# A change to a kernel

A Trainium2 kernel in Tile. Each change is traced through the code before it is run; then its result is given, and at the end why.

## The inputs

From the reference program:

~~~python
D_MODEL = 1024
BATCH = 1
SEQ = 1024
DEPTH = 2
N_MIXERS = 2
RMS_EPS = 1e-6
LN_EPS = 1e-5
GMLP_EXPAND = 2
GMLP_WIDTH = GMLP_EXPAND * D_MODEL
GMLP_CHUNK = 128
GMLP_GROUPS = 8
GMLP_GROUP_WIDTH = GMLP_WIDTH // GMLP_GROUPS
HEAD_DIM = 64
HEADS_PER_GROUP = D_MODEL // HEAD_DIM
DILATED_GROUPS = ((128, 1), (512, 4), (2048, 16))
N_DIL_GROUPS = len(DILATED_GROUPS)
ATTN_WIDTH = HEADS_PER_GROUP * HEAD_DIM
ATTN_BLOCK = 128
ROPE_THETA = 10000.0
N_A_LAYERS = (DEPTH + 1) // 2
N_B_LAYERS = DEPTH // 2
kernel_name = "hybrid_gmlp_dilated_attn_trunk"
_drawn_inputs = setup_inputs
def setup_inputs(seed: int = 0) -> dict:
    key = jax.random.key(seed)
    ks = jax.random.split(key, 12)
    D = D_MODEL
    x = jax.random.normal(ks[0], (BATCH, SEQ, D), jnp.float32)
    norm_pre = 1.0 + 0.05 * jax.random.normal(ks[1], (DEPTH, D), jnp.float32)
    norm_post = 1.0 + 0.05 * jax.random.normal(ks[2], (DEPTH, D), jnp.float32)
    a_w_in = jax.random.normal(ks[3], (N_A_LAYERS, D, 3 * GMLP_WIDTH), jnp.float32) * D ** -0.5
    a_ln_g = 1.0 + 0.05 * jax.random.normal(ks[4], (N_A_LAYERS, GMLP_WIDTH), jnp.float32)
    a_ln_b = 0.02 * jax.random.normal(ks[5], (N_A_LAYERS, GMLP_WIDTH), jnp.float32)
    a_w_s = jax.random.normal(ks[6], (N_A_LAYERS, GMLP_GROUPS, GMLP_CHUNK, GMLP_CHUNK), jnp.float32) * GMLP_CHUNK ** -0.5
    a_b_s = 1.0 + 0.1 * jax.random.normal(ks[7], (N_A_LAYERS, GMLP_GROUPS, GMLP_CHUNK), jnp.float32)
    a_w_out = jax.random.normal(ks[8], (N_A_LAYERS, GMLP_WIDTH, D), jnp.float32) * GMLP_WIDTH ** -0.5
    b_w_in = jax.random.normal(ks[9], (N_B_LAYERS, D, N_DIL_GROUPS * 3 * ATTN_WIDTH + ATTN_WIDTH), jnp.float32) * D ** -0.5
    b_w_out = jax.random.normal(ks[10], (N_B_LAYERS, ATTN_WIDTH, D), jnp.float32) * ATTN_WIDTH ** -0.5
    return {"x": x, "norm_pre": norm_pre, "norm_post": norm_post,
            "a_w_in": a_w_in, "a_ln_g": a_ln_g, "a_ln_b": a_ln_b, "a_w_s": a_w_s,
            "a_b_s": a_b_s, "a_w_out": a_w_out, "b_w_in": b_w_in, "b_w_out": b_w_out}
def setup_inputs(seed=0):
    import zlib
    import numpy as np
    out = dict(_drawn_inputs(seed))
    spreads = {}
    factors = {'a_ln_b': 5.168}
    for name, (base, spread) in spreads.items():
        noise = np.random.default_rng([zlib.crc32(name.encode()), seed]).standard_normal(out[name].shape)
        drawn = base * np.exp(spread * noise) if base else spread * noise
        out[name] = __import__('jax').numpy.asarray(drawn.astype(out[name].dtype))
    for name, factor in factors.items():
        out[name] = (out[name] * factor).astype(out[name].dtype)
    return out
~~~

## The kernel

This version passes the check below.

~~~python
from collections import deque
from contextlib import ExitStack
import concourse.bass as bass
import concourse.tile as tile
from concourse import mybir
from concourse._compat import with_exitstack
from concourse.masks import make_identity
F32 = mybir.dt.float32
F32R = mybir.dt.float32r
AF = mybir.ActivationFunctionType
ALU = mybir.AluOpType
P = 128
T = 1024
D = 1024
NT = T // P
NK = D // P
GW = 2048
NG = 8
HD = 64
DILS = (1, 4, 8)
RATE = 0.55
WAIT = 8
RMS_EPS = 1e-6
LN_EPS = 1e-5
@with_exitstack
def trunk_kernel(
    ctx: ExitStack,
    tc: tile.TileContext,
    x: bass.AP,
    gpre: bass.AP,
    gpost: bass.AP,
    wv: bass.AP,
    wuz: bass.AP,
    lng: bass.AP,
    lnb: bass.AP,
    wst: bass.AP,
    bsp: bass.AP,
    woa: bass.AP,
    wb: bass.AP,
    wob: bass.AP,
    cosd: bass.AP,
    sind: bass.AP,
    maskd: bass.AP,
    mask2d: bass.AP,
    out: bass.AP,
):
    nc = tc.nc
    const = ctx.enter_context(tc.tile_pool(name="const", bufs=1))
    hpool = ctx.enter_context(tc.tile_pool(name="hpool", bufs=1))
    wp = ctx.enter_context(tc.tile_pool(name="wp", bufs=1))
    dram = ctx.enter_context(tc.tile_pool(name="dram", bufs=1, space=bass.MemoryType.DRAM))
    ps = ctx.enter_context(tc.tile_pool(name="ps", bufs=1, space=bass.MemoryType.PSUM))
    ident = const.tile([P, P], F32, name="ident")
    make_identity(nc, ident)
    nhalf = const.tile([P, 8], F32, name="nhalf")
    nc.vector.memset(nhalf, -0.5)
    x1d = dram.tile([T, D], F32, name="x1d")
    vd = [dram.tile([T, 256], F32, name=f"vd{g}") for g in range(NG)]
    yad = [dram.tile([P, T], F32, name=f"yad{c}") for c in range(16)]
    ybd = [dram.tile([P, T], F32, name=f"ybd{c}") for c in range(6)]
    od = [[dram.tile([3, T, 132], F32, name=f"od{q}_{pr}") for pr in range(2)] for q in range(4)]
    PSB = {"mm": 4, "s": 2, "t": 2}
    def psum(tag, shape, name):
        return ps.tile(shape, F32, tag=tag, bufs=PSB[tag], name=name)
    def mm3(pso, l_hi, l_lo, r_hi, r_lo, start, stop):
        nc.tensor.matmul(out=pso, lhsT=l_hi, rhs=r_hi, start=start, stop=False)
        nc.tensor.matmul(out=pso, lhsT=l_hi, rhs=r_lo, start=False, stop=False)
        nc.tensor.matmul(out=pso, lhsT=l_lo, rhs=r_hi, start=False, stop=stop)
    def add(out, a, b, eng=None):
        (eng or nc.vector).tensor_tensor(out=out, in0=a, in1=b, op=ALU.add)
    def sub(out, a, b, eng=None):
        (eng or nc.vector).tensor_tensor(out=out, in0=a, in1=b, op=ALU.subtract)
    def mul(out, a, b, eng=None):
        (eng or nc.vector).tensor_tensor(out=out, in0=a, in1=b, op=ALU.mult)
    def split(hi, lo, src):
        nc.scalar.copy(out=hi, in_=src)
        sub(lo, src, hi.bitcast(F32))
    def rstd_of(pool, sq, name):
        ms = pool.tile([P, 1], F32, tag="ms", name=f"ms_{name}", bufs=4)
        add(ms, sq[:, 0:1], sq[:, 1:2])
        nc.vector.tensor_scalar(out=ms, in0=ms, scalar1=1.0 / D, scalar2=RMS_EPS, op0=ALU.mult, op1=ALU.add)
        r = pool.tile([P, 1], F32, tag="rstd", name=f"rstd_{name}", bufs=4)
        nc.gpsimd.tensor_tensor(out=r, in0=ms, in1=nhalf[:, 0:1], op=ALU.pow)
        return r
    def squares(pool, sq, dh, src, name):
        junk = pool.tile([P, 512], F32, tag="junk", bufs=1, name=f"jk_{name}_{dh}")
        nc.scalar.activation(out=junk, in_=src, func=AF.Square, accum_out=sq[:, dh:dh + 1])
    def new_ops(name):
        his, los = {}, {}
        for i in range(1, 8):
            his[i] = hpool.tile([P, 4, 512], F32R, tag=f"ohi{i}", name=f"{name}_hi{i}")
            los[i] = hpool.tile([P, 4, 512], F32R, tag=f"olo{i}", name=f"{name}_lo{i}")
        return his, los
    flip = [0]
    def put_op(ops, i, a, t, name):
        flip[0] ^= 1
        pt = psum("s" if flip[0] else "t", [P, 4, P], f"pt_{name}_{i}")
        for j in range(4):
            nc.tensor.transpose(out=pt[:, j, :], in_=a[:, j * P:(j + 1) * P], identity=ident)
        split(ops[0][i][:, :, t * P:(t + 1) * P], ops[1][i][:, :, t * P:(t + 1) * P], pt)
    def put_top(ops, h0, t, name):
        put_op(ops, 1, h0[:, 0:512], t, name)
        put_op(ops, 2, h0[:, 512:1024], t, name)
    def put_rest(pool, ops, h0, h1, t, name):
        s = pool.tile([P, 4, 512], F32, tag="sums", bufs=1, name=f"sums_{name}")
        add(s[:, 0], h1[:, 0:512], h1[:, 512:1024])
        sub(s[:, 1], s[:, 0], h0[:, 0:512], nc.gpsimd)
        sub(s[:, 2], h0[:, 0:512], h1[:, 0:512], nc.gpsimd)
        sub(s[:, 3], h0[:, 512:1024], s[:, 1], nc.gpsimd)
        for i, a in ((4, h1[:, 512:1024]), (5, s[:, 0]), (6, s[:, 1]), (7, s[:, 2]), (3, s[:, 3])):
            put_op(ops, i, a, t, name)
    def norm_rows(pool, h, xt, gb, name):
        sq = pool.tile([P, 2], F32, tag="sqn", name=f"sqn_{name}", bufs=4)
        for dh in range(2):
            squares(pool, sq, dh, xt[:, dh * 512:dh * 512 + 512], name)
        r = rstd_of(pool, sq, name)
        nc.vector.scalar_tensor_tensor(out=h, in0=xt, scalar=r, in1=gb, op0=ALU.mult, op1=ALU.mult)
    def wtile(pool, tag, shape, dt, name):
        return pool.tile(shape, dt, tag=tag, bufs=WBUF[id(pool)][tag], name=name)
    WBUF = {id(wp): {"wraw": 5, "wt": 3, "whi": 4, "wlo": 4}}
    NORMAL = (1, 6, 2, 7, 5, 4, 3)
    EARLY = (1, 2, 4, 5, 6, 7, 3)
    def wprep(pool, src, shape, order, name):
        b = []
        for j in range(4):
            w = wtile(pool, "wraw", shape, F32, f"wb{j}_{name}")
            nc.sync.dma_start(out=w, in_=src(j))
            b.append(w)
        b11, b12, b21, b22 = b
        t1, t2, t4 = (wtile(pool, "wt", shape, F32, f"wt{j}_{name}") for j in (1, 2, 4))
        sub(t1, b12, b11, nc.gpsimd)
        sub(t2, b22, t1, nc.gpsimd)
        sub(b12, b22, b12, nc.gpsimd)
        sub(t4, b21, t2, nc.gpsimd)
        raws = {1: b11, 6: t2, 2: b21, 7: b12, 5: t1, 4: t4, 3: b22}
        def get(i):
            hi = wtile(pool, "whi", shape, F32R, f"whi{i}_{name}")
            lo = wtile(pool, "wlo", shape, F32R, f"wlo{i}_{name}")
            split(hi, lo, raws[i])
            return hi, lo
        return {i: get(i) for i in order}
    def seven(product, order, tags, NH, new, out, name, consume):
        J = range(NH)
        n = 0
        ms = {}
        def news(nm):
            return [new(f"{nm}_{j}_{name}") for j in J]
        for i in order:
            p = [psum(tags[n % 4], [P, 512], f"p{i}{j}_{name}") for j in J]
            n += 1
            yield from product(i, p)
            early = order is EARLY
            if i == 1:
                m1 = news("m1")
                for j in J:
                    nc.scalar.copy(out=m1[j], in_=p[j])
            elif i == 2:
                c = out(0, 0) or (news("c11") if early else m1)
                for j in J:
                    add(c[j], p[j], m1[j])
                consume(0, 0, c)
            elif i == 6:
                u2 = m1 if early else news("u2")
                for j in J:
                    add(u2[j], p[j], m1[j])
                if early:
                    u4 = news("u4")
                    for j in J:
                        add(u4[j], u2[j], m5[j], nc.gpsimd)
            elif i == 7:
                u3 = u2 if early else news("u3")
                for j in J:
                    add(u3[j], p[j], u2[j])
                if early:
                    for j in J:
                        add(m5[j], u3[j], m5[j], nc.gpsimd)
                        add(m4[j], u3[j], m4[j], nc.gpsimd)
                    consume(1, 1, m5)
                    consume(1, 0, m4)
            elif i == 5:
                m5 = out(1, 1) or news("m5")
                for j in J:
                    nc.scalar.copy(out=m5[j], in_=p[j])
                if not early:
                    u4 = u2
                    for j in J:
                        add(u4[j], u2[j], m5[j], nc.gpsimd)
                        add(m5[j], u3[j], m5[j], nc.gpsimd)
                    consume(1, 1, m5)
            elif i == 4:
                if early:
                    m4 = out(1, 0) or news("m4")
                    for j in J:
                        nc.scalar.copy(out=m4[j], in_=p[j])
                else:
                    c = out(1, 0) or u3
                    for j in J:
                        add(c[j], p[j], u3[j])
                    consume(1, 0, c)
            else:
                c = out(0, 1) or u4
                for j in J:
                    add(c[j], p[j], u4[j])
                consume(0, 1, c)
    def proj_t(src, ops, new, name, consume, out=lambda th, ct: None, order=NORMAL):
        w = wprep(wp, lambda j: src[:, j], [P, 4, P], order, name)
        def product(i, pp):
            whi, wlo = w[i]
            for k in range(4):
                mm3(pp[0], whi[:, k, :], wlo[:, k, :], ops[0][i][:, k, :], ops[1][i][:, k, :], k == 0, k == 3)
                yield
        def outs(th, ct):
            o = out(th, ct)
            return None if o is None else [o]
        yield from seven(product, order, ("mm",) * 4, 1, new, outs, name, lambda th, ct, a: consume(th, ct, a[0]))
    def run(gen):
        for _ in gen:
            pass
    actx = ExitStack()
    stp = actx.enter_context(tc.tile_pool(name="stp", bufs=1, reuse_waits="tile"))
    stats = stp.tile([P, NT, NG, 6], F32, name="stats")
    mv = stp.tile([P, NT, 2], F32, name="mv")
    lrs = stp.tile([P, NT], F32, name="lrs")
    lms = stp.tile([P, NT], F32, name="lms")
    WK = 6
    aops = new_ops("a")
    with ExitStack() as vctx:
        vp = vctx.enter_context(tc.tile_pool(name="vp", bufs=1, reuse_waits="tile"))
        WBUF[id(vp)] = {"wraw": 4, "wt": 3, "whi": 2, "wlo": 2}
        sp = vctx.enter_context(tc.tile_pool(name="sp", bufs=1, reuse_waits="tile"))
        g0b = sp.tile([P, D], F32, name="g0b")
        hh = {}
        for t in (0, 1, 2, 3, 4, 5, 6, 7):
            xt = sp.tile([P, D], F32, tag="wk", bufs=WK, name=f"x_{t}")
            nc.sync.dma_start(out=xt, in_=x[t * P:(t + 1) * P, :])
            if t == 0:
                nc.sync.dma_start(out=g0b, in_=gpre[0].partition_broadcast(P))
            norm_rows(sp, xt, xt, g0b, f"a{t}")
            hh[t] = xt
            if t < 4:
                put_top(aops, hh[t], t, f"a{t}")
            else:
                put_rest(sp, aops, hh[t - 4], hh[t], t - 4, f"a{t - 4}")
        for cv in range(4):
            order = EARLY if cv == 0 else NORMAL
            wk = [wprep(pool, lambda j, kh=kh: wv[cv, kh, :, j], [P, 2, 256], order, f"v{cv}{kh}") for kh, pool in enumerate((wp, vp))]
            def product(i, pp):
                for j in range(2):
                    for jj in range(2):
                        ts = slice((2 * j + jj) * P, (2 * j + jj + 1) * P)
                        for k in range(4):
                            whi, wlo = wk[k // 2][i]
                            mm3(pp[j][:, jj * 256:jj * 256 + 256], aops[0][i][:, k, ts], aops[1][i][:, k, ts], whi[:, k % 2, :], wlo[:, k % 2, :], k == 0, k == 3)
                        yield
            def newv(n):
                return vp.tile([P, 512], F32, tag="vu", bufs=8, name=f"v_{n}")
            def consume(th, nh, aps):
                g = 2 * cv + nh
                for j in range(2):
                    o = aps[j]
                    nc.scalar.activation(out=o, in_=o, func=AF.Gelu)
                    for jj in range(2):
                        t = 4 * th + 2 * j + jj
                        nc.vector.bn_stats(out=stats[:, t, g, :], in_=o[:, jj * 256:jj * 256 + 256])
                    r0 = (4 * th + 2 * j) * P
                    nc.sync.dma_start(out=vd[g][r0:r0 + 2 * P, :].rearrange("(b p) c -> p b c", p=P), in_=o.rearrange("p (b c) -> p b c", c=256))
            run(seven(product, order, ("mm", "mm", "s", "t"), 2, newv, lambda th, nh: None, f"v{cv}", consume))
    for t in range(NT):
        nc.vector.bn_aggr(out=mv[:, t, :], in_=stats[:, t, :, :])
    nc.vector.tensor_scalar(out=lms, in0=mv[:, :, 1], scalar1=LN_EPS, scalar2=None, op0=ALU.add)
    nc.gpsimd.tensor_tensor(out=lrs, in0=lms, in1=nhalf, op=ALU.pow)
    yp = actx.enter_context(tc.tile_pool(name="yp", bufs=1, reuse_waits="tile"))
    with ExitStack() as uctx:
        ap = uctx.enter_context(tc.tile_pool(name="ap", bufs=1, reuse_waits="tile"))
        for g in range(NG):
            def newa(n):
                return ap.tile([P, 512], F32, tag="u", bufs=13, name=f"a_{n}")
            v = ap.tile([P, NT, 256], F32, tag="v", bufs=2, name=f"v{g}")
            nc.sync.dma_start(out=v, in_=vd[g].rearrange("(b p) c -> p b c", p=P))
            lgb = ap.tile([P, 256], F32, tag="lgb", bufs=2, name=f"lgb{g}")
            lbb = ap.tile([P, 256], F32, tag="lbb", bufs=2, name=f"lbb{g}")
            nc.sync.dma_start(out=lgb, in_=lng[g].partition_broadcast(P))
            nc.sync.dma_start(out=lbb, in_=lnb[g].partition_broadcast(P))
            ws = ap.tile([P, P], F32, tag="ws", bufs=2, name=f"ws{g}")
            nc.sync.dma_start(out=ws, in_=wst[g])
            nc.gpsimd.affine_select(out=ws, in_=ws, pattern=[[1, P]], compare_op=ALU.is_ge, fill=0.0, base=0, channel_multiplier=-1)
            bb = ap.tile([P, P], F32, tag="bb", bufs=2, name=f"bb{g}")
            nc.sync.dma_start(out=bb, in_=bsp[g].partition_broadcast(P))
            us = {}
            def u_out(th, ct, o):
                nc.scalar.activation(out=o, in_=o, func=AF.Gelu)
                us[th, ct] = o
            run(proj_t(wuz[2 * g], aops, newa, f"u{g}", u_out))
            for t in range(NT):
                nc.vector.tensor_scalar(out=v[:, t, :], in0=v[:, t, :], scalar1=mv[:, t, 0:1], scalar2=lrs[:, t:t + 1], op0=ALU.subtract, op1=ALU.mult)
            mul(v, v, lgb.unsqueeze(1).broadcast_to([P, NT, 256]))
            add(v, v, lbb.unsqueeze(1).broadcast_to([P, NT, 256]))
            def z_out(th, ct, sz):
                nc.scalar.activation(out=sz, in_=sz, func=AF.Silu)
                psv = psum("s", [P, 4, P], f"psv_{g}_{ct}_{th}")
                for j in range(4):
                    nc.tensor.matmul(out=psv[:, j, :], lhsT=v[:, 4 * th + j, ct * P:ct * P + P], rhs=ws, start=True, stop=True)
                sv = newa(f"sv_{g}_{ct}_{th}")
                add(sv.rearrange("p (n t) -> p n t", t=P), psv, bb.unsqueeze(1).broadcast_to([P, 4, P]))
                mul(sz, sz, us[th, ct], nc.gpsimd)
                mul(sv, sv, sz)
                nc.sync.dma_start(out=yad[2 * g + ct][:, th * 512:th * 512 + 512], in_=sv)
            run(proj_t(wuz[2 * g + 1], aops, newa, f"z{g}", z_out))
    WK = 9
    bops = new_ops("b")
    with ExitStack() as octx:
        op = octx.enter_context(tc.tile_pool(name="op", bufs=1, reuse_waits="tile"))
        gpb = op.tile([P, D], F32, name="gpb")
        nc.sync.dma_start(out=gpb, in_=gpost[0].partition_broadcast(P))
        g1b = op.tile([P, D], F32, name="g1b")
        nc.sync.dma_start(out=g1b, in_=gpre[1].partition_broadcast(P))
        yts, sq2, hs = {}, {}, {}
        def wout_unit(tiles, dh):
            nm = f"{dh}_{tiles[0]}_{len(tiles)}"
            ds_ = slice(dh * 512, dh * 512 + 512)
            nt = len(tiles) // 2
            po = {}
            for t in tiles:
                po[t] = psum("mm", [P, 512], f"po_{dh}_{t}")
                if t not in yts:
                    yts[t] = op.tile([P, D], F32, tag="wk", bufs=WK, name=f"yt_{t}")
                    sq2[t] = op.tile([P, 2], F32, tag="sq2", bufs=8, name=f"sq2_{t}")
            for c in range(16):
                wr = wtile(wp, "wraw", [P, 512], F32, f"wr_{nm}_{c}")
                nc.sync.dma_start(out=wr, in_=woa[c, dh])
                oh = wtile(wp, "whi", [P, 512], F32R, f"oh_{nm}_{c}")
                ol = wtile(wp, "wlo", [P, 512], F32R, f"ol_{nm}_{c}")
                split(oh, ol, wr)
                yr = yp.tile([P, 2, nt, P], F32, tag="yr", bufs=4, name=f"yr_{nm}_{c}")
                t0 = tiles[0] * P
                nc.sync.dma_start(out=yr.rearrange("p h n t -> p h (n t)"), in_=yad[c].rearrange("p (h t) -> p h t", h=2)[:, :, t0:t0 + nt * P])
                yh = yp.tile([P, 2 * nt, P], F32R, tag="yh", bufs=3, name=f"yh_{nm}_{c}")
                yl = yp.tile([P, 2 * nt, P], F32R, tag="yl", bufs=3, name=f"yl_{nm}_{c}")
                split(yh, yl, yr.rearrange("p h n t -> p (h n) t"))
                for n, t in enumerate(tiles):
                    mm3(po[t], yh[:, n, :], yl[:, n, :], oh, ol, c == 0, c == 15)
            for t in tiles:
                nc.vector.tensor_copy(out=yts[t][:, ds_], in_=po[t])
                squares(op, sq2[t], dh, po[t], f"o{t}")
        def post(t):
            r = rstd_of(op, sq2[t], f"pa_{t}")
            xt = op.tile([P, D], F32, tag="wk", bufs=WK, name=f"xr_{t}")
            nc.sync.dma_start(out=xt, in_=x[t * P:(t + 1) * P, :])
            nc.vector.scalar_tensor_tensor(out=yts[t], in0=yts[t], scalar=r, in1=gpb, op0=ALU.mult, op1=ALU.mult)
            add(xt, xt, yts[t])
            nc.sync.dma_start(out=x1d[t * P:(t + 1) * P, :], in_=xt)
            norm_rows(op, yts[t], xt, g1b, f"b{t}")
            hs[t] = yts[t]
            if t < 4:
                put_top(bops, hs[t], t, f"b{t}")
            else:
                put_rest(op, bops, hs[t - 4], hs[t], t - 4, f"b{t - 4}")
        wout_unit((0, 1, 4, 5), 0)
        wout_unit((0, 1, 4, 5), 1)
        for t in (0, 4, 1, 5):
            post(t)
        wout_unit((2, 3, 6, 7), 0)
        wout_unit((2, 6), 1)
        post(2)
        post(6)
        wout_unit((3, 7), 1)
        post(3)
        post(7)
    actx.close()
    bctx = ExitStack()
    bp = bctx.enter_context(tc.tile_pool(name="bp", bufs=1, reuse_waits="tile"))
    def toks(a, g, b0, nb):
        if g == 0:
            return a[:, b0 * P:(b0 + nb) * P]
        if g == 1:
            n = b0 % 2
            return a.rearrange("p (l r) -> p r l", r=4)[:, b0 // 2, n * P:(n + nb) * P]
        return a.rearrange("p (l r) -> p r l", r=8)[:, b0, :]
    cos_t = bp.tile([P, T], F32, name="cos_t")
    sin_t = bp.tile([P, T], F32, name="sin_t")
    mask = bp.tile([P, 256], F32, name="mask")
    mask2 = bp.tile([P, P], F32, name="mask2")
    nc.sync.dma_start(out=cos_t, in_=cosd)
    nc.sync.dma_start(out=sin_t, in_=sind)
    nc.sync.dma_start(out=mask, in_=maskd)
    nc.sync.dma_start(out=mask2, in_=mask2d)
    def newb(n):
        return bp.tile([P, 512], F32, tag="u", bufs=10, name=f"b_{n}")
    def qk_tile(n):
        return bp.tile([P, T], F32, tag="qk", bufs=5, name=n)
    VS, QK, SZ = {}, {}, {}
    YL = {}
    def v_chunk(q, g, order=NORMAL):
        vts = [qk_tile(f"vt_{q}_{g}_{pr}") for pr in range(2)]
        yield from proj_t(wb[q * 10 + g * 3], bops, newb, f"bv{q}{g}", lambda th, ct, o: None,
                          lambda th, ct: vts[ct][:, th * 512:th * 512 + 512], order)
        for pr in range(2):
            V = bp.tile([P, 8, 2, 65], F32, tag="V", bufs=3, name=f"V_{q}_{g}_{pr}")
            nc.gpsimd.memset(V[:, :, :, 64:65], 1.0)
            for b4 in range(2):
                pt = psum("t", [P, 4, P], f"pvt_{q}_{g}_{pr}_{b4}")
                for j in range(4):
                    nc.tensor.transpose(out=pt[:, j, :], in_=toks(vts[pr], g, 4 * b4 + j, 1), identity=ident)
                nc.scalar.copy(out=V[:, 4 * b4:4 * b4 + 4, :, 0:64], in_=pt.rearrange("p j (h d) -> p j h d", d=64))
                yield
            VS[q, g, pr] = V
    def qk_chunk(q, g, pr):
        nm = f"{q}_{g}_{pr}"
        Qt = qk_tile(f"Q_{nm}")
        Kt = qk_tile(f"K_{nm}")
        got = {}
        def qk_out(th, xy, a):
            ts = slice(th * 512, th * 512 + 512)
            c = newb(f"c{xy}{th}_{nm}")
            mul(c, a, cos_t[:, ts])
            mul(a, a, sin_t[:, ts])
            got[th, xy] = (c, a)
            if (th, 1 - xy) not in got:
                return
            xc, xs = got[th, 0]
            yc, ys = got[th, 1]
            sub(xc, xc, ys)
            add(yc, yc, xs)
            for i, (dst, o) in enumerate(((Qt, 0), (Qt, 64), (Kt, 0), (Kt, 64))):
                nc.sync.dma_start(out=dst[o:o + 32, ts], in_=xc[32 * i:32 * i + 32, :])
                nc.sync.dma_start(out=dst[o + 32:o + 64, ts], in_=yc[32 * i:32 * i + 32, :])
        yield from proj_t(wb[q * 10 + g * 3 + 1 + pr], bops, newb, f"bqk{nm}", qk_out)
        QK[q, g, pr] = (Qt, Kt)
    def z_chunk(q):
        def z_out(th, ct, o):
            nc.scalar.activation(out=o, in_=o, func=AF.Silu)
            SZ[q, th, ct] = o
        yield from proj_t(wb[q * 10 + 9], bops, newb, f"bz{q}", z_out)
    def attention(q, g, pr):
        nm = f"{q}_{g}_{pr}"
        V = VS[q, g, pr]
        Qt, Kt = QK[q, g, pr]
        its = [(b4, b2, hh) for b4 in range(2) for b2 in range(2) for hh in range(2)]
        Ot, S, PTs = {}, {}, {}
        def prev_of(b):
            return (g == 0 and b > 0) or (g == 1 and b % 2 == 1)
        def scores(it):
            b4, b2, hh = it
            nn = f"{nm}_{b4}_{b2}_{hh}"
            hs_ = slice(64 * hh, 64 * hh + 64)
            if b4 not in Ot:
                Ot[b4] = bp.tile([P, 4, 2, 66], F32, tag="O", bufs=2, name=f"O_{nm}_{b4}")
            O = Ot[b4]
            pss = psum("s", [P, 2, 256], f"s_{nn}")
            St = bp.tile([P, 2, 256], F32, tag="St", bufs=2, name=f"St_{nn}")
            S[it] = St
            for j in range(2):
                bl = 2 * b2 + j
                b = 4 * b4 + bl
                prev = prev_of(b)
                o0 = 0 if prev else P
                nc.tensor.matmul(out=pss[:, j, o0:256], lhsT=toks(Qt[hs_, :], g, b, 1), rhs=toks(Kt[hs_, :], g, b - prev, 1 + prev), start=True, stop=True)
            for j in range(2):
                bl = 2 * b2 + j
                o0 = 0 if prev_of(4 * b4 + bl) else P
                mk = mask[:, o0:256] if g < 2 else mask2
                nc.vector.tensor_tensor_reduce(
                    out=St[:, j, o0:256], in0=pss[:, j, o0:256], in1=mk, scale=-0.125, scalar=3.0e38,
                    op0=ALU.add, op1=ALU.min, accum_out=O[:, bl, hh, 65:66])
                nc.scalar.activation(out=St[:, j, o0:256], in_=St[:, j, o0:256], func=AF.Exp, scale=-1.0, bias=O[:, bl, hh, 65:66])
        def transp(it):
            b4, b2, hh = it
            nn = f"{nm}_{b4}_{b2}_{hh}"
            St = S.pop(it)
            pT = psum("t", [P, 4, P], f"pT_{nn}")
            PT = bp.tile([P, 4, P], F32, tag="PT", bufs=2, name=f"PT_{nn}")
            PTs[it] = PT
            which = []
            for j in range(2):
                for kk in range(2):
                    if kk == 0 and not prev_of(4 * b4 + 2 * b2 + j):
                        continue
                    which.append(2 * j + kk)
                    nc.tensor.transpose(out=pT[:, 2 * j + kk, :], in_=St[:, j, kk * P:(kk + 1) * P], identity=ident)
            if which == [1, 3]:
                nc.scalar.copy(out=PT.rearrange("p (j k) i -> p j k i", k=2)[:, :, 1], in_=pT.rearrange("p (j k) i -> p j k i", k=2)[:, :, 1])
            else:
                nc.scalar.copy(out=PT[:, which[0]:4], in_=pT[:, which[0]:4])
        def values(it):
            b4, b2, hh = it
            nn = f"{nm}_{b4}_{b2}_{hh}"
            PT = PTs.pop(it)
            po = psum("t", [P, 2, 65], f"po_{nn}")
            for j in range(2):
                b = 4 * b4 + 2 * b2 + j
                prev = prev_of(b)
                if prev:
                    nc.tensor.matmul(out=po[:, j, :], lhsT=PT[:, 2 * j, :], rhs=V[:, b - 1, hh, :], start=True, stop=False)
                nc.tensor.matmul(out=po[:, j, :], lhsT=PT[:, 2 * j + 1, :], rhs=V[:, b, hh, :], start=not prev, stop=True)
            O = Ot[b4]
            nc.vector.tensor_copy(out=O[:, 2 * b2:2 * b2 + 2, hh, 0:65], in_=po)
            if (b2, hh) != (1, 1):
                return
            dv = od[q][pr][g]
            ov = O.rearrange("p b h w -> p b (h w)")
            if g == 0:
                nc.sync.dma_start(out=dv.rearrange("(b i) w -> i b w", i=P)[:, 4 * b4:4 * b4 + 4, :], in_=ov)
            elif g == 1:
                d4 = dv.rearrange("(n i r) w -> i r n w", i=P, r=4)
                o4 = ov.rearrange("p (r n) w -> p r n w", n=2)
                for n in range(2):
                    nc.sync.dma_start(out=d4[:, 2 * b4:2 * b4 + 2, n, :], in_=o4[:, :, n, :])
            else:
                nc.sync.dma_start(out=dv.rearrange("(i b) w -> i b w", b=8)[:, 4 * b4:4 * b4 + 4, :], in_=ov)
        n = len(its)
        for s in range(n + 2):
            if s >= 2:
                values(its[s - 2])
            if 1 <= s <= n:
                transp(its[s - 1])
            if s < n:
                scores(its[s])
            yield
    def merge(q, pr):
        pend = []
        def finish(b2, o):
            nm = f"{q}_{pr}_{b2}"
            th, w = b2 // 2, b2 % 2
            pt = psum("t", [P, 2, P], f"pot_{nm}")
            for j in range(2):
                nc.tensor.transpose(out=pt[:, j, :], in_=o[:, j * P:(j + 1) * P], identity=ident)
            sz = SZ[q, th, pr][:, w * 256:w * 256 + 256]
            mul(sz, pt.rearrange("p j i -> p (j i)"), sz)
            if w == 0:
                return
            c = 2 * q + pr
            full = SZ[q, th, pr]
            ts = slice(th * 512, th * 512 + 512)
            if q < 3:
                nc.sync.dma_start(out=ybd[c][:, ts], in_=full)
            else:
                split(YL[c][:, 0, ts], YL[c][:, 1, ts], full)
        for b2 in range(4):
            nm = f"{q}_{pr}_{b2}"
            mg = bp.tile([P, 3, 2, 132], F32, tag="mg", bufs=1, name=f"mg_{nm}")
            for g in range(3):
                nc.sync.dma_start(out=mg[:, g], in_=od[q][pr][g].rearrange("(b i) w -> i b w", i=P)[:, 2 * b2:2 * b2 + 2, :])
            mw = mg.rearrange("p g b (h w) -> p g (b h) w", w=66)
            sm = mw[:, :, :, 64]
            nmx = mw[:, :, :, 65]
            m = bp.tile([P, 4], F32, tag="m", bufs=2, name=f"m_{nm}")
            e = bp.tile([P, 3, 4], F32, tag="e", bufs=2, name=f"e_{nm}")
            nc.vector.tensor_tensor(out=m, in0=nmx[:, 0], in1=nmx[:, 1], op=ALU.min)
            nc.vector.tensor_tensor(out=m, in0=m, in1=nmx[:, 2], op=ALU.min)
            sub(e, m.unsqueeze(1).broadcast_to([P, 3, 4]), nmx)
            nc.scalar.activation(out=e, in_=e, func=AF.Exp)
            mul(sm, sm, e)
            add(m, sm[:, 0], sm[:, 1])
            add(m, m, sm[:, 2])
            nc.vector.reciprocal(out=m, in_=m)
            mul(e, e, m.unsqueeze(1).broadcast_to([P, 3, 4]))
            om = mw[:, :, :, 0:64].rearrange("p g b d -> p (g b) d")
            mul(om, om, e.rearrange("p g b -> p (g b)").unsqueeze(2).broadcast_to([P, 12, 64]))
            o = bp.tile([P, 256], F32, tag="o", bufs=1, name=f"o_{nm}")
            o3 = o.rearrange("p (b d) -> p b d", d=64)
            add(o3, mw[:, 0, :, 0:64], mw[:, 1, :, 0:64])
            add(o3, o3, mw[:, 2, :, 0:64])
            pend.append((b2, o))
            yield
            if len(pend) > 1:
                finish(*pend.pop(0))
            yield
        yield
        yield
        finish(*pend.pop(0))
        yield
    side = deque()
    credit = [0.0]
    now = [0]
    def later(gen, wait=0):
        side.append((now[0] + wait, gen))
    def step_side(force=False):
        while side:
            at, gen = side[0]
            if at > now[0] and not force:
                return False
            try:
                next(gen)
                return True
            except StopIteration:
                side.popleft()
        return False
    def drive(gen):
        for _ in gen:
            now[0] += 1
            credit[0] = min(credit[0] + RATE, 2.0)
            if credit[0] >= 1.0:
                credit[0] -= 1.0
                step_side()
    for q in range(4):
        for g in range(3):
            drive(v_chunk(q, g, EARLY if q == 0 and g == 0 else NORMAL))
            if g == 0 and q > 0:
                later(merge(q - 1, 0))
                later(merge(q - 1, 1))
            for pr in range(2):
                drive(qk_chunk(q, g, pr))
                later(attention(q, g, pr), WAIT)
        drive(z_chunk(q))
    for c in (6, 7):
        YL[c] = hpool.tile([P, 2, T], F32R, tag=("ohi1", "olo1")[c - 6], name=f"yl{c}")
    while step_side(True):
        pass
    for pr in range(2):
        run(merge(3, pr))
    htags = [f"o{w}{i}" for i in NORMAL[1:] for w in ("hi", "lo")]
    for c in range(6):
        YL[c] = hpool.tile([P, 2, T], F32R, tag=htags[2 * c], name=f"yl{c}")
        for th in range(2):
            ts = slice(th * 512, th * 512 + 512)
            yr = wtile(wp, "wt", [P, 512], F32, f"byr_{c}_{th}")
            nc.sync.dma_start(out=yr, in_=ybd[c][:, ts])
            split(YL[c][:, 0, ts], YL[c][:, 1, ts], yr)
    bctx.close()
    cctx = ExitStack()
    cp = cctx.enter_context(tc.tile_pool(name="cp", bufs=1, reuse_waits="tile"))
    WO = []
    for c in range(8):
        if c < 6:
            w = hpool.tile([P, 2, D], F32R, tag=htags[2 * c + 1], name=f"wo{c}")
        else:
            w = cp.tile([P, 2, D], F32R, tag="wo", bufs=2, name=f"wo{c}")
        WO.append(w)
        for dh in range(2):
            wr = wtile(wp, "wraw", [P, 512], F32, f"bwr_{c}_{dh}")
            nc.sync.dma_start(out=wr, in_=wob[c, dh])
            split(w[:, 0, dh * 512:dh * 512 + 512], w[:, 1, dh * 512:dh * 512 + 512], wr)
    gqb = cp.tile([P, D], F32, name="gqb")
    nc.sync.dma_start(out=gqb, in_=gpost[1].partition_broadcast(P))
    for t in range(NT):
        tsl = slice(t * P, (t + 1) * P)
        xt = cp.tile([P, D], F32, tag="xr", bufs=3, name=f"bxr_{t}")
        nc.sync.dma_start(out=xt, in_=x1d[tsl, :])
        po = [psum("mm", [P, 512], f"bpo_{t}_{dh}") for dh in range(2)]
        for c in range(8):
            for dh in range(2):
                ds_ = slice(dh * 512, dh * 512 + 512)
                mm3(po[dh], YL[c][:, 0, tsl], YL[c][:, 1, tsl], WO[c][:, 0, ds_], WO[c][:, 1, ds_], c == 0, c == 7)
        yt = cp.tile([P, D], F32, tag="yt", bufs=3, name=f"byt_{t}")
        sq = cp.tile([P, 2], F32, tag="sq2", bufs=4, name=f"bsq2_{t}")
        for dh in range(2):
            ds_ = slice(dh * 512, dh * 512 + 512)
            squares(cp, sq, dh, po[dh], f"bo{t}")
            mul(yt[:, ds_], po[dh], gqb[:, ds_])
        r = rstd_of(cp, sq, f"pb_{t}")
        nc.vector.scalar_tensor_tensor(out=xt, in0=yt, scalar=r, in1=xt, op0=ALU.mult, op1=ALU.add)
        nc.sync.dma_start(out=out[tsl, :], in_=xt)
    cctx.close()
def _consts(np):
    inv = (1.0 / (np.float32(10000.0) ** (np.arange(0, HD, 2, dtype=np.float32) / np.float32(HD)))).astype(np.float32)
    ang = (np.arange(T, dtype=np.float32)[:, None] * inv[None, :]).astype(np.float32)
    cos = np.ascontiguousarray(np.tile(np.cos(ang).astype(np.float32).T, (4, 1)))
    sin = np.ascontiguousarray(np.tile(np.sin(ang).astype(np.float32).T, (4, 1)))
    neg = np.float32(-1.0e30)
    i = np.arange(P)[:, None]
    j = np.arange(2 * P)[None, :]
    rel = P + i - j
    mask = np.where((rel >= 0) & (rel <= P), np.float32(0.0), neg).astype(np.float32)
    j2 = np.arange(P)[None, :]
    mask2 = np.where((i % 2 == j2 % 2) & (j2 <= i), np.float32(0.0), neg).astype(np.float32)
    return cos, sin, mask, mask2
def kernel(x, norm_pre, norm_post, a_w_in, a_ln_g, a_ln_b, a_w_s, a_b_s, a_w_out, b_w_in, b_w_out):
    import numpy as np
    import concourse.bacc as _bacc
    from concourse.bass_utils import run_bass_kernel_spmd as _run
    c = np.ascontiguousarray
    xs = c(np.asarray(x)[0])
    def blocks(w, n):
        return w.reshape(2, 4, P, 2, n).transpose(2, 0, 3, 1, 4).reshape(P, 4, 4, n)
    aw = np.asarray(a_w_in)[0]
    wv = np.stack([blocks(aw[:, GW + 512 * i:GW + 512 * i + 512], 256) for i in range(4)])
    wv = wv.reshape(4, P, 4, 2, 2, 256).transpose(0, 3, 1, 2, 4, 5)
    wuz = np.stack([blocks(aw[:, o + 256 * g:o + 256 * g + 256], P) for g in range(NG) for o in (0, 2 * GW)])
    wst = c(np.asarray(a_w_s)[0].transpose(0, 2, 1))
    woa = np.asarray(a_w_out)[0].reshape(16, P, 2, 512).transpose(0, 2, 1, 3)
    bw = np.asarray(b_w_in)[0]
    cols = []
    for q in range(4):
        for g in range(3):
            b0 = g * 3072
            cols.append(b0 + 2048 + q * 256 + np.arange(256))
            for pr in range(2):
                hA = (4 * q + 2 * pr) * HD
                hB = hA + HD
                r32 = np.arange(32)
                base = [b0 + hA, b0 + hB, b0 + 1024 + hA, b0 + 1024 + hB]
                cols.append(np.concatenate([o + r32 for o in base] + [o + 32 + r32 for o in base]))
        cols.append(9216 + q * 256 + np.arange(256))
    wb = np.stack([blocks(bw[:, cc], P) for cc in cols])
    wob = np.asarray(b_w_out)[0].reshape(8, P, 2, 512).transpose(0, 2, 1, 3)
    cos, sin, mask, mask2 = _consts(np)
    ins = [
        ("x", xs),
        ("gpre", c(np.asarray(norm_pre))),
        ("gpost", c(np.asarray(norm_post))),
        ("wv", c(wv)),
        ("wuz", c(wuz)),
        ("lng", c(np.asarray(a_ln_g)[0].reshape(NG, 256))),
        ("lnb", c(np.asarray(a_ln_b)[0].reshape(NG, 256))),
        ("wst", wst),
        ("bsp", c(np.asarray(a_b_s)[0])),
        ("woa", c(woa)),
        ("wb", c(wb)),
        ("wob", c(wob)),
        ("cosd", cos),
        ("sind", sin),
        ("maskd", mask),
        ("mask2d", mask2),
    ]
    nc = _bacc.Bacc("TRN2", target_bir_lowering=False, num_devices=1, dynamic_dma_scratch_size=1024)
    arrays, args = {}, []
    for name, a in ins:
        arrays[f"in_{name}_dram"] = a
        args.append(nc.dram_tensor(f"in_{name}_dram", a.shape, mybir.dt.from_np(a.dtype), kind="ExternalInput").ap())
    args.append(nc.dram_tensor("out_0_dram", (T, D), F32, kind="ExternalOutput").ap())
    with tile.TileContext(nc, schedule_with_timeline_sim=True) as tc:
        trunk_kernel(tc, *args)
    r = _run(nc, [arrays], core_ids=[0])
    return r.results[0]["out_0_dram"].reshape(1, T, D)
~~~

## The check

Each version is built for the chip and then run in the instruction-level simulator with its race detector on. The run must end, and the outputs must be finite and agree with the reference within bounds. A version can fail by a data race, a semaphore race, a deadlock, NaN or inf, wrong values, a read of memory that it has not written, or a refusal by the build. The simulator fills memory that was never written with NaN and refuses most reads of bytes that still belong to an earlier tile. Tile gives a tile its slot at its first write; tiles of one tag take their slots in the order in which the code first writes them, while other ready work may be reordered; a deadlock over slots is found when the kernel is built.

## Change 1, to the kernel above

~~~diff
--- before.py
+++ after.py
@@ -718,7 +718,7 @@
         arrays[f"in_{name}_dram"] = a
         args.append(nc.dram_tensor(f"in_{name}_dram", a.shape, mybir.dt.from_np(a.dtype), kind="ExternalInput").ap())
     args.append(nc.dram_tensor("out_0_dram", (T, D), F32, kind="ExternalOutput").ap())
-    with tile.TileContext(nc, schedule_with_timeline_sim=True) as tc:
+    with tile.TileContext(nc, linearize=True) as tc:
         trunk_kernel(tc, *args)
     r = _run(nc, [arrays], core_ids=[0])
     return r.results[0]["out_0_dram"].reshape(1, T, D)
~~~

### Trace

1. The single hunk alters the `TileContext` constructor: `schedule_with_timeline_sim=True` goes, `linearize=True` comes. No shape, operand, index or tag is edited. What may change is the order in which traced instructions are issued. The places concerned are all tags with rotating slots: `wk`, `ms`, `wraw`, `wt`, `whi`, `wlo`, `vu`, `u`, `qk`, and the PSUM tags `mm`, `s`, `t`.

2. Meaning of the flag. The implementation of `linearize` is not printed. Its name says that instructions keep one line, the order in which the Python code traces them. The passing version lets the scheduler move ready work forward. So the question for each tag is: walking the code strictly from top to bottom, does a tile's first write ever need a slot whose holder is still to be read further down?

3. First loop, tag `wk`, `WK = 6`. `x_0` to `x_5` take six slots. `x_6` needs `x_0`, whose last reader is `put_rest(sp, aops, hh[t - 4], hh[t], ...)` at t=4. That is traced before t=6. `x_7` can take the slot of `x_4`, last read at t=4 too. Both close in program order.

4. Small tags in that loop. `sums` and `junk` have one buffer each; every use is finished within its own call. `put_op` alternates `s` and `t`, two banks each, and `split(..., pt)` reads the bank before the next call. `aops` tiles have one tag each and a single instance so far. Program order suffices here.

5. First weights, cv=0, kh=0, pool `wp`: `{"wraw": 5, "wt": 3, "whi": 4, "wlo": 4}`. `wb0` to `wb3` take four of five `wraw` slots; `t1`, `t2`, `t4` take three of three `wt` slots. `sub(b12, b22, b12, nc.gpsimd)` writes in place. Nothing waits for a slot yet.

6. The last line is `return {i: get(i) for i in order}`. It is a dict comprehension, so all seven `get(i)` calls are traced before `wprep` returns. With `EARLY = (1, 2, 4, 5, 6, 7, 3)` the splits write `whi1`, `whi2`, `whi4`, `whi5` into the four slots, and likewise four `wlo` slots. The fifth call, `get(6)`, starts with `nc.scalar.copy(out=hi, in_=src)`, the first write of `whi6`, which needs the slot of `whi1`.

7. Who frees `whi1`? Its readers are its own `sub(lo, src, hi.bitcast(F32))`, already traced, and the `mm3` calls in `product(1, p)`, reached through `run(seven(...))`. That line comes after the whole `wk` list is built, meaning after all seven splits for kh=0 and all seven for kh=1. So the release of `whi1` depends on matmuls that sit later in the line than the copy for `whi6`, while the copy waits for that release.

8. Could laziness break this? `seven` is a generator, but `wprep` is an ordinary function with no `yield`, and `get` runs eagerly. Could the four slots be enough because the pool sees fewer than seven tiles? No: each `get` makes a fresh `pool.tile` with tag `whi`, seven against four. In kh=1 it is seven against two, from `"whi": 2`.

9. Why the former version got through: tags are first written in code order, but matmuls of product 1 only need `whi`/`wlo` of index 1 from both pools and can be moved ahead of the split for index 6. In kh=1 the vp splits for 1 and 2 likewise go ahead. That freedom is exactly what a fixed line takes away.

10. Later places: every `proj_t` in the u, z and b phases begins with the same `wprep(wp, ...)`, so it would meet the same shortage. `wout_unit` allocates `whi` and `wlo` one per c and reads them at once, so it would be fine. Dependencies and semaphores remain generated, so no race arises from the hunk.

11. Weighing. The certain shortage under program order is the fifth `whi` tile in the very first `wprep`: a write waiting for a release that waits for later matmuls. The build tracks slots and is expected to report it as a deadlock. The remaining doubt is whether `linearize` fixes the traced order or merely serialises an order already scheduled; in the latter case the kernel would pass. The forecast is a deadlock over the `whi` slots.

Verdict before the run: it deadlocks (chance of passing: 12 in 100).

### Result

The version deadlocked.

~~~text
DeadlockException: Deadlock detected!
Tile whi6_v00_495 (needed by I-497, InstTensorCopy from kernel.py::76) is waiting for a slot of tag 'whi' of pool 'wp' (bufs=4); all of that tag's slots are held by whi1_v00_479, whi2_v00_483, whi4_v00_487, whi5_v00_491.
If the tiles on a line above must be live at the same time, raise bufs= for their tag or give some of them another tag.
  line 721, in kernel: with tile.TileContext(nc, linearize=True) as tc:
~~~

## Trying a fix

Steps 6 and 7 found this: I-497, the copy of `whi6_v00`, waits while `whi1`, `whi2`, `whi4` and `whi5` hold all 4 slots of `whi` in `wp`. Each split must be traced just before its product. In `merge`, tag `o` needs its reads traced earlier too.

~~~diff
--- before.py
+++ after.py
@@ -139,5 +139,5 @@
             split(hi, lo, raws[i])
             return hi, lo
-        return {i: get(i) for i in order}
+        return get
     def seven(product, order, tags, NH, new, out, name, consume):
         J = range(NH)
@@ -206,5 +206,5 @@
         w = wprep(wp, lambda j: src[:, j], [P, 4, P], order, name)
         def product(i, pp):
-            whi, wlo = w[i]
+            whi, wlo = w(i)
             for k in range(4):
                 mm3(pp[0], whi[:, k, :], wlo[:, k, :], ops[0][i][:, k, :], ops[1][i][:, k, :], k == 0, k == 3)
@@ -246,9 +246,10 @@
             wk = [wprep(pool, lambda j, kh=kh: wv[cv, kh, :, j], [P, 2, 256], order, f"v{cv}{kh}") for kh, pool in enumerate((wp, vp))]
             def product(i, pp):
+                wi = [get(i) for get in wk]
                 for j in range(2):
                     for jj in range(2):
                         ts = slice((2 * j + jj) * P, (2 * j + jj + 1) * P)
                         for k in range(4):
-                            whi, wlo = wk[k // 2][i]
+                            whi, wlo = wi[k // 2]
                             mm3(pp[j][:, jj * 256:jj * 256 + 256], aops[0][i][:, k, ts], aops[1][i][:, k, ts], whi[:, k % 2, :], wlo[:, k % 2, :], k == 0, k == 3)
                         yield
@@ -563,10 +564,9 @@
             pend.append((b2, o))
             yield
-            if len(pend) > 1:
+            if pend:
                 finish(*pend.pop(0))
             yield
         yield
         yield
-        finish(*pend.pop(0))
         yield
     side = deque()
~~~

Each product now makes its own `whi` and `wlo` pair, so 4 or even 2 slots suffice. `merge` finishes each `o` before the next is written, which its one buffer needs; a second would overrun SBUF by the count. Counted along the yields, `qk` peaks at 4 of 5, `u` at 9 of 10 and `vu` at 8 of 8. The remaining risk is a miscount in that interleaving, or an unknown effect of `linearize`. Chance of passing: 84 in 100.

The patched version passed the check.

The pass confirms that the lazy splits cure the fault with `linearize=True` kept; the patched version was not run on a chip. They give up tracing the splits of a whole `wprep` ahead of its products, and `merge` gives up most of the gap between an `o` and its `finish`. No run tested the `merge` edits alone, so their need rests on the count, as does the claim that a second `o` buffer would overrun SBUF.

## Why change 1 failed

The deciding rule is that with all instructions in one traced line a slot is free only once the holder's last use, read or write, has been traced. It comes from the message together with the code's order; the flag's implementation is not printed, so its meaning is inferred from its name and this result. Before the change, the scheduler could issue ready matmuls ahead of a later split, which protected the eager comprehension.

On a chip. The build stops while the instructions are being ordered, so no program exists and nothing reaches a chip.

The trace in hindsight. Steps 6 and 7 decided it, and they hold: the eager comprehension, and `whi1` still to be read by matmuls traced later.

Step 2 rested on the flag's name. The result bears that reading out and settles the doubt in step 11, that the flag might merely serialise a scheduled order. The patched version passes with the flag kept.

The list in step 1 is not complete: among others it leaves out `v`, `yr`, `V`, `O`, `St`, `PT` and the `o` of `merge`, whose tiles also take turns in the slots of one tag.

Step 10 looked at later places for the `whi` and `wlo` tags only. By the code's order, `merge` holds one `o` in `pend` while it writes the next, with `bufs=1`; no run showed this as a fault.

To carry over. When a change fixes all instructions in one line in traced order, as `linearize=True` does here, count for each tag, at every first write, the new tile and the tiles of that tag already written whose last use, read or write, is traced only later; more of these than `bufs` is a deadlock, even where a reordering scheduler had passed. A tile whose last use has been traced no longer counts, even if an older tile is still held: in the first `vu` group `u4` takes the slots of `c11` while `m1` is still in use.
